# Router top-k: latent tokens searched as two halves on separate partition groups and merged, with the late step order rearranged

A Trainium2 kernel in raw Bass, reviewed for correctness before it was run.

## The reference

~~~python
import math
import jax
import jax.numpy as jnp
from jax import lax
import numpy as np
D_MODEL = 1024
BATCH = 1
SEQ = 128
DEPTH = 1
DEC_BATCH = 1
DEC_SEQ = 512
PAST_LEN = 128
GRID_W = 64
HG_HEADS = 4
HG_DK = 128
HG_DV = 128
HG_CHUNK = 64
DA_HEADS = 4
DA_DQK = 64
DA_DV = 2 * DA_DQK
Q_BLOCK = 128
N_EXPERTS = 16
EC_CAPACITY = 2
D_FF_EXPERT = 1024
ROPE_BASE = 10000.0
EPS = 1e-6
HG_W = HG_HEADS * HG_DK
HG_WV = HG_HEADS * HG_DV
DA_WQK = DA_HEADS * 2 * DA_DQK
DA_WV = DA_HEADS * DA_DV
SPLIT_SIZES = (HG_W, HG_W, HG_W, HG_WV, HG_WV, DA_WQK, DA_WQK, DA_WV, 2 * D_MODEL)
N_IN = sum(SPLIT_SIZES)
kernel_name = 'hybrid_hgrn2_diffattn_ec_moe_diffusion_step'
def rms_norm(x, w):
    xf = x.astype(jnp.float32)
    y = xf * lax.rsqrt(jnp.mean(xf * xf, axis=-1, keepdims=True) + EPS)
    return (y * w.astype(jnp.float32)).astype(x.dtype)
def axial_rope_tables(rows):
    n_freq = DA_DQK // 4
    inv = ROPE_BASE ** (-jnp.arange(n_freq, dtype=jnp.float32) / n_freq)
    row = jnp.repeat(jnp.arange(rows, dtype=jnp.float32), GRID_W)
    col = jnp.tile(jnp.arange(GRID_W, dtype=jnp.float32), rows)
    ang = jnp.stack([row[:, None] * inv, col[:, None] * inv], axis=1)
    return jnp.cos(ang), jnp.sin(ang)
def apply_axial_rope(x, cos, sin):
    B, T, H, M, _ = x.shape
    xr = x.reshape(B, T, H, M, 2, 2, DA_DQK // 4)
    x1, x2 = xr[..., 0, :], xr[..., 1, :]
    c = cos.astype(x.dtype)[None, :, None, None]
    s = sin.astype(x.dtype)[None, :, None, None]
    out = jnp.stack([x1 * c - x2 * s, x2 * c + x1 * s], axis=-2)
    return out.reshape(x.shape)
def hgrn2_scan(q, f, i, s0):
    B, T, H, dk = q.shape
    dv = i.shape[-1]
    nc = T // HG_CHUNK
    def chunks(a):
        return a.astype(jnp.float32).reshape(B, nc, HG_CHUNK, H, a.shape[-1]).transpose(1, 0, 3, 2, 4)
    ff = f.astype(jnp.float32)
    mask = jnp.tril(jnp.ones((HG_CHUNK, HG_CHUNK), dtype=bool))[None, None, :, :, None]
    def step(S, inp):
        qc, lfc, kc, vc = inp
        b = jnp.cumsum(lfc, axis=2)
        inter = jnp.einsum('bhtd,bhde->bhte', qc * jnp.exp(b), S)
        rel = jnp.where(mask, b[:, :, :, None, :] - b[:, :, None, :, :], -jnp.inf)
        attn = jnp.einsum('bhtd,bhtsd,bhsd->bhts', qc, jnp.exp(rel), kc)
        o = inter + jnp.einsum('bhts,bhse->bhte', attn, vc)
        bL = b[:, :, -1]
        S = jnp.exp(bL)[..., None] * S + jnp.einsum('bhsd,bhse->bhde', kc * jnp.exp(bL[:, :, None] - b), vc)
        return S, o
    S, o = lax.scan(step, s0.astype(jnp.float32),
                    (chunks(q), chunks(jnp.log(ff)), chunks(1.0 - ff), chunks(i)))
    o = o.transpose(1, 0, 3, 2, 4).reshape(B, T, H, dv)
    return o, S
def hgrn2_branch(hq, hff, hfb, hi, hg, lb, norm_w, s0):
    B, T, _ = hq.shape
    q = jax.nn.silu(hq).reshape(B, T, HG_HEADS, HG_DK)
    i = hi.reshape(B, T, HG_HEADS, HG_DV)
    def forget(z, lbd):
        f = lbd + (1.0 - lbd) * jax.nn.sigmoid(z.astype(jnp.float32))
        return f.reshape(B, T, HG_HEADS, HG_DK)
    o_f, s_f = hgrn2_scan(q, forget(hff, lb[0]), i, s0[:, 0])
    o_b, s_b = hgrn2_scan(q[:, ::-1], forget(hfb, lb[1])[:, ::-1], i[:, ::-1], s0[:, 1])
    o = rms_norm(o_f + o_b[:, ::-1], norm_w).astype(hq.dtype).reshape(B, T, HG_WV)
    return o * jax.nn.silu(hg), jnp.stack([s_f, s_b], axis=1)
def diff_attention(q, k, v, lam, lam_init, subln_w):
    B, Tq, H, _, d = q.shape
    nb = Tq // Q_BLOCK
    qb = q.reshape(B, nb, Q_BLOCK, H, 2, d).transpose(1, 0, 2, 3, 4, 5)
    scale = d ** -0.5
    def block(qblk):
        s = jnp.einsum('bqhmd,bkhmd->bhmqk', qblk, k, preferred_element_type=jnp.float32) * scale
        p = jax.nn.softmax(s, axis=-1)
        a = p[:, :, 0] - lam * p[:, :, 1]
        return jnp.einsum('bhqk,bkhe->bqhe', a.astype(v.dtype), v)
    o = lax.map(block, qb)
    o = o.transpose(1, 0, 2, 3, 4).reshape(B, Tq, H, DA_DV)
    o = rms_norm(o, subln_w) * (1.0 - lam_init)
    return o.reshape(B, Tq, DA_WV)
def mixer(h, w_in, b_gate, lb, hgrn_norm_w, qk_norm_w, lam, lam_init, subln_w,
          w_bh, w_ba, w_out, ctx_k, ctx_v, s0, rope):
    B, T, _ = h.shape
    split_at = [int(s) for s in np.cumsum(SPLIT_SIZES)[:-1]]
    hq, hff, hfb, hi, hg, dq, dk, dv, gl = jnp.split(h @ w_in, split_at, axis=-1)
    o_h, s_new = hgrn2_branch(hq, hff, hfb, hi, hg, lb, hgrn_norm_w, s0)
    q = rms_norm(dq.reshape(B, T, DA_HEADS, 2, DA_DQK), qk_norm_w[0])
    k = rms_norm(dk.reshape(B, T, DA_HEADS, 2, DA_DQK), qk_norm_w[1])
    v = dv.reshape(B, T, DA_HEADS, DA_DV)
    if rope is None:
        keys, vals = k, v
    else:
        q = rope(q)
        keys = jnp.concatenate([ctx_k.astype(k.dtype), rope(k)], axis=1)
        vals = jnp.concatenate([ctx_v.astype(v.dtype), v], axis=1)
    o_a = diff_attention(q, keys, vals, lam, lam_init, subln_w)
    g = jax.nn.sigmoid((gl + b_gate).astype(jnp.float32)).astype(h.dtype)
    g_h, g_a = jnp.split(g, 2, axis=-1)
    merged = g_h * (o_h @ w_bh) + g_a * (o_a @ w_ba)
    return merged @ w_out, k, v, s_new
def ec_moe(h, router_w, w_gate, w_up, w_down):
    B, T, D = h.shape
    cap = EC_CAPACITY * T // N_EXPERTS
    aff = jax.nn.softmax(jnp.einsum('btd,de->bte', h, router_w, preferred_element_type=jnp.float32), axis=-1)
    gate, idx = lax.top_k(jnp.swapaxes(aff, 1, 2), cap)
    flat = idx.reshape(B, N_EXPERTS * cap)
    xg = jnp.take_along_axis(h, flat[..., None], axis=1).reshape(B, N_EXPERTS, cap, D)
    a = jax.nn.silu(jnp.einsum('becd,edf->becf', xg, w_gate)) * jnp.einsum('becd,edf->becf', xg, w_up)
    y = jnp.einsum('becf,efd->becd', a, w_down) * gate[..., None].astype(h.dtype)
    return jnp.zeros_like(h).at[jnp.arange(B)[:, None], flat].add(y.reshape(B, N_EXPERTS * cap, D))
def trunk_layer(x, mod, norm1_w, norm2_w, mp, moe_p, ctx_k, ctx_v, s0, rope):
    sh1, sc1, g1, sh2, sc2, g2 = jnp.split(mod, 6, axis=-1)
    h = rms_norm(x, norm1_w) * (1.0 + sc1) + sh1
    y, k, v, s_new = mixer(h, *mp, ctx_k, ctx_v, s0, rope)
    x = x + g1 * y
    h = rms_norm(x, norm2_w) * (1.0 + sc2) + sh2
    x = x + g2 * ec_moe(h, *moe_p)
    return x, k, v, s_new
def setup_inputs(seed: int = 0) -> dict:
    key = jax.random.key(seed)
    ks = jax.random.split(key, 26)
    def nrm(k, shape, s):
        return jax.random.normal(k, shape, jnp.float32) * s
    D = D_MODEL
    return {
        'x_prompt': nrm(ks[0], (BATCH, SEQ, D), 1.0),
        'x_sample': nrm(ks[1], (DEC_BATCH, DEC_SEQ, D), 1.0),
        'cache_k': nrm(ks[2], (DEC_BATCH, DEPTH, PAST_LEN, DA_HEADS, 2, DA_DQK), 1.0),
        'cache_v': nrm(ks[3], (DEC_BATCH, DEPTH, PAST_LEN, DA_HEADS, DA_DV), 1.0),
        'state_hgrn': nrm(ks[4], (DEC_BATCH, DEPTH, 2, HG_HEADS, HG_DK, HG_DV), 0.5),
        'c': nrm(ks[5], (DEC_BATCH, D), 1.0),
        'c_ctx': nrm(ks[6], (D,), 1.0),
        'norm1_w': 1.0 + nrm(ks[7], (DEPTH, D), 0.02),
        'norm2_w': 1.0 + nrm(ks[8], (DEPTH, D), 0.02),
        'w_mod': nrm(ks[9], (DEPTH, D, 6 * D), 0.5 * D ** -0.5),
        'b_mod': nrm(ks[10], (DEPTH, 6 * D), 0.02),
        'w_in': nrm(ks[11], (DEPTH, D, N_IN), D ** -0.5),
        'b_gate': nrm(ks[12], (DEPTH, 2 * D), 0.02),
        'hgrn_lb_logits': nrm(ks[13], (2, DEPTH + 1, HG_W), 0.1),
        'hgrn_norm_w': 1.0 + nrm(ks[14], (DEPTH, HG_HEADS, HG_DV), 0.02),
        'qk_norm_w': 1.0 + nrm(ks[15], (DEPTH, 2, DA_DQK), 0.02),
        'diff_lambda': nrm(ks[16], (DEPTH, 4, DA_DQK), 0.1),
        'diff_subln_w': 1.0 + nrm(ks[17], (DEPTH, DA_DV), 0.02),
        'w_branch_hgrn': nrm(ks[18], (DEPTH, HG_WV, D), HG_WV ** -0.5),
        'w_branch_attn': nrm(ks[19], (DEPTH, DA_WV, D), DA_WV ** -0.5),
        'w_out': nrm(ks[20], (DEPTH, D, D), D ** -0.5),
        'router_w': nrm(ks[21], (DEPTH, D, N_EXPERTS), D ** -0.5),
        'w_exp_gate': nrm(ks[22], (DEPTH, N_EXPERTS, D, D_FF_EXPERT), D ** -0.5),
        'w_exp_up': nrm(ks[23], (DEPTH, N_EXPERTS, D, D_FF_EXPERT), D ** -0.5),
        'w_exp_down': nrm(ks[24], (DEPTH, N_EXPERTS, D_FF_EXPERT, D), D_FF_EXPERT ** -0.5),
    }
def reference(x_prompt, x_sample, cache_k, cache_v, state_hgrn, c, c_ctx,
              norm1_w, norm2_w, w_mod, b_mod, w_in, b_gate, hgrn_lb_logits, hgrn_norm_w,
              qk_norm_w, diff_lambda, diff_subln_w, w_branch_hgrn, w_branch_attn, w_out,
              router_w, w_exp_gate, w_exp_up, w_exp_down):
    lb_all = jnp.cumsum(jax.nn.softmax(hgrn_lb_logits.astype(jnp.float32), axis=1), axis=1)
    rows = x_sample.shape[1] // GRID_W
    cos, sin = axial_rope_tables(rows)
    def rope(t):
        return apply_axial_rope(t, cos, sin)
    cond_ctx = jax.nn.silu(c_ctx)[None]
    cond_lat = jax.nn.silu(c)
    s0_ctx = jnp.zeros((x_prompt.shape[0], 2, HG_HEADS, HG_DK, HG_DV), jnp.float32)
    yp, ys = x_prompt, x_sample
    k_list, v_list, s_list = [], [], []
    for l in range(DEPTH):
        lam_init = 0.8 - 0.6 * math.exp(-0.3 * l)
        lv = diff_lambda[l].astype(jnp.float32)
        lam = jnp.exp(jnp.sum(lv[0] * lv[1])) - jnp.exp(jnp.sum(lv[2] * lv[3])) + lam_init
        mp = (w_in[l], b_gate[l], lb_all[:, l], hgrn_norm_w[l], qk_norm_w[l], lam, lam_init,
              diff_subln_w[l], w_branch_hgrn[l], w_branch_attn[l], w_out[l])
        moe_p = (router_w[l], w_exp_gate[l], w_exp_up[l], w_exp_down[l])
        mod_ctx = (cond_ctx @ w_mod[l] + b_mod[l])[:, None, :]
        yp, k_l, v_l, s_l = trunk_layer(yp, mod_ctx, norm1_w[l], norm2_w[l], mp, moe_p,
                                        None, None, s0_ctx, None)
        k_list.append(k_l)
        v_list.append(v_l)
        s_list.append(s_l.astype(x_prompt.dtype))
        mod_lat = (cond_lat @ w_mod[l] + b_mod[l])[:, None, :]
        ys, _, _, _ = trunk_layer(ys, mod_lat, norm1_w[l], norm2_w[l], mp, moe_p,
                                  cache_k[:, l], cache_v[:, l], state_hgrn[:, l], rope)
    new_cache_k = jnp.stack(k_list, axis=1)
    new_cache_v = jnp.stack(v_list, axis=1)
    new_state_hgrn = jnp.stack(s_list, axis=1)
    return (yp, ys, new_cache_k, new_cache_v, new_state_hgrn)
_drawn_inputs = setup_inputs
def setup_inputs(seed=0):
    import zlib
    import numpy as np
    out = dict(_drawn_inputs(seed))
    spreads = {}
    factors = {'cache_k': 3.467,
     'cache_v': 2.863,
     'state_hgrn': 8.0,
     'norm1_w': 3.01,
     'norm2_w': 8.0,
     'b_gate': 8.0,
     'hgrn_norm_w': 8.0,
     'qk_norm_w': 2.776,
     'diff_lambda': 7.664,
     'diff_subln_w': 25.076}
    for name, (base, spread) in spreads.items():
        noise = np.random.default_rng([zlib.crc32(name.encode()), seed]).standard_normal(out[name].shape)
        drawn = base * np.exp(spread * noise) if base else spread * noise
        out[name] = jnp.asarray(drawn.astype(out[name].dtype))
    for name, factor in factors.items():
        out[name] = (out[name] * factor).astype(out[name].dtype)
    return out
~~~

## The kernel before

This version passed the check below.

Parts that the change does not touch are left out, as marked.

~~~python
from contextlib import ExitStack
import concourse.bass as bass
from concourse import mybir
F32 = mybir.dt.float32
F32R = mybir.dt.float32r
U32 = mybir.dt.uint32
U8 = mybir.dt.uint8
I32 = mybir.dt.int32
ALU = mybir.AluOpType
ACT = mybir.ActivationFunctionType
AX_X = mybir.AxisListType.X
P = 128
D = 1024
KD = D // P
NCTX, NLAT, NPAST = 128, 512, 128
T = NCTX + NLAT
NT = T // P
H = 4
DQK = 64
NE = 16
CAP_LAT, CAP_CTX = 2 * NLAT // NE, 2 * NCTX // NE
CAP = CAP_LAT + CAP_CTX
EPS = 1e-6
SCALE = DQK ** -0.5
LAM_INIT = 0.2
LEVELS = 7
C_HQ, C_FF, C_FB, C_HI, C_HG, C_DQ, C_DK, C_DV, C_GL = (512 * i for i in range(9))
TOK = [C_DQ, C_DK, C_DV, C_HI, C_HG]
K_ID, K_MASK, K_RESET, K_SEL, K_COS, K_SIN = 0, 128, 128 + 14 * 64, 1664, 2048, 2304
K_N = K_SIN + 256
M8 = 14 * 64 // 4
K_COLS = 245
def fused_step(nc, A, outs):
    y_prompt, y_sample, new_k, new_v, new_state = outs
    xn_rows = nc.dram_tensor("xn_rows", (T, D), F32, kind="Internal").ap()
    gl_raw = nc.dram_tensor("gl_raw", (16, P, T), F32, kind="Internal").ap()
# ... lines 37 to 39 left out
    with ExitStack() as ctx:
        def sem(name):
            return ctx.enter_context(nc.semaphore(name))
        N_ARENA = 30680
        arena = ctx.enter_context(nc.sbuf_tensor("arena", [P, N_ARENA], F32))[:, :]
# ... lines 45 to 50 left out
        NRAW = 3
        raw = [take(2048) for _ in range(NRAW)]
        o_x = top[0]
        X = take(12544)
# ... lines 55 to 68 left out
        HALF = (slice(0, 64), slice(64, 128))
# ... lines 70 to 136 left out
        QB = part(11264, 1280).rearrange("p (d t) -> p d t", d=2)
# ... lines 138 to 142 left out
        E = [part(4480, 1280).rearrange("p (d t) -> p d t", d=2), part(5760, 1280).rearrange("p (d t) -> p d t", d=2)]
        B_KB, B_BB, B_E = 1280, 3200, (4480, 5760)
        KC = [part(b, 640) for b in (7040, 11264)]
        QC = [part(b, 640) for b in (8320, 10624)]
# ... lines 147 to 150 left out
        SC = part(9600, 768).rearrange("p (d j e) -> p d j e", d=2, j=3)
        SO = part(10368, 256).rearrange("p (d e) -> p d e", d=2)
# ... lines 153 to 158 left out
        sq2 = part(10240, 1024)
        h2 = [part(b, 1024).rearrange("p (k t) -> p k t", k=KD) for b in (9216, 8192)]
        aff = part(11648, NT * NE).rearrange("p (i e) -> p i e", i=NT)
        brow11 = part(11776, 512)
        router = part(11520, 128).rearrange("p (k e) -> p k e", k=8)
        G1 = arena[:, o_vso:o_vso + 2048].rearrange("p (c n) -> p c n", c=2)
        m0 = o_vso + 2560
        vals = arena[:, m0 + 128:m0 + 208]
        idxf = arena[:, m0 + 208:m0 + 288]
        idxu = arena[:, m0 + 288:m0 + 368].bitcast(U32)
        gT = arena[:, m0 + 368:m0 + 384]
        iT = arena[:, m0 + 384:m0 + 400].bitcast(U32)
        gcur = arena[:, m0 + 400:m0 + 402]
        icur = arena[:, m0 + 402:m0 + 404].bitcast(U32)
        iscat = arena[:, m0 + 404:m0 + 405].bitcast(U32)
        iscatc = arena[:, m0 + 405:m0 + 406].bitcast(U32)
        iS = arena[:, m0 + 408:m0 + 424].bitcast(U32)
        iC = arena[:, m0 + 424:m0 + 440].bitcast(U32)
        A2f = arena[:, m0 + 512:m0 + 1152].rearrange("p (k t) -> p k t", k=KD)
        B2f = arena[:, m0 + 1152:m0 + 1792].rearrange("p (k t) -> p k t", k=KD)
        G2 = arena[:, m0 + 1792:m0 + 2816]
        xg = arena[:, m0 + 2816:m0 + 3840]
        aa = arena[:, m0 + 3840:m0 + 4864]
        assert 4864 <= 5120
        work = aa[:, 0:512]
        JOIN = 6
        CTXR = slice(32, 32 + NE)
        CTXC = slice(8 * JOIN, 8 * JOIN + CAP_CTX)
        G2s = G2
        NRE = 6
        eraw = [part(0, 2048), part(2048, 2048), part(4096, 2048)] + raw
        ye = part(6144, 1024)
        xgt = part(7168, 640)
        xgt3 = xgt.rearrange("p (k t) -> p k t", k=KD)
        NHL = 3
        Wh = [ctx.enter_context(nc.sbuf_tensor(f"w_hi{s}", [P, 2048], F32R))[:, :] for s in range(NHL)]
        Wl = [ctx.enter_context(nc.sbuf_tensor(f"w_lo{s}", [P, 2048], F32R))[:, :] for s in range(NHL)]
        act_hi = ctx.enter_context(nc.sbuf_tensor("act_hi", [P, KD, T], F32R))[:, :, :]
        act_lo = ctx.enter_context(nc.sbuf_tensor("act_lo", [P, KD, T], F32R))[:, :, :]
        brow = arena[:, o_vso + 2048:o_vso + 2560]
        yq = [v_hg, arena[:, o_vso + 2560:o_vso + 5120].rearrange("p (i n) -> p i n", i=NT)]
        kctx = yq[1][:, 0, :]
        NEW = 4
        EWh, EWl = (ws + [a[:, 3:, :].rearrange("p k t -> p (k t)")[:, 0:2048]] for ws, a in ((Wh, act_hi), (Wl, act_lo)))
        xh, xl = (w[:, 0, :].rearrange("p (k t) -> p k t", k=KD) for w in (act_hi, act_lo))
        xh1, xl1 = (w[:, 2, :].rearrange("p (k t) -> p k t", k=KD) for w in (act_hi, act_lo))
        ah, al = (w[:, 1, :].rearrange("p (k t) -> p k t", k=KD) for w in (act_hi, act_lo))
        PS = ctx.enter_context(nc.psum_tensor("ps", [P, 4096], F32))[:, :]
        def pair(n):
            return PS[:, 1024 * n:1024 * n + 1024]
        def bank(b):
# ... lines 210 to 218 left out
        USE = {}
# ... lines 220 to 223 left out
        PIECES, RAWNO, SPLITNO, RELEASE = [], {}, {}, {}
# ... lines 225 to 231 left out
        def mod_piece(j, s):
            piece(("mod", j, s), [(0, 512, 4, rows(w_mod, 512 * j, 512, 4 * s, 4))], split=False)
        def mod_pieces(j):
            for s in range(2):
                mod_piece(j, s)
        ITER = [(h, i) for h in range(H) for i in range(NT)]
        NI = len(ITER)
        STEPS = []
        FIRST = (0, 2, 1, 3)
# ... lines 241 to 328 left out
        LEVEL_SPLITS = {(0, 2): ("q", 1), (0, 4): ("gl", 6), (0, 6): ("f", 2), (1, 2): ("q", 2), (2, 0): ("f", 3), (2, 2): ("q", 3), (2, 4): ("gl", 7)}
        for h in range(H):
# ... lines 331 to 376 left out
            if h + 1 < H:
# ... lines 378 to 380 left out
                else:
                    STEPS.append(("mod", 6 + h))
            else:
                STEPS.append(("lo", ("br", 1, 0)))
# ... lines 385 to 393 left out
        LATE = [4, 5, 10, 11]
        for c in range(8):
            if c >= 2:
                STEPS.append(("my", c))
            if c == 3:
                split("br", 0, 1)
            STEPS.append(("mrg", c))
            if c in (1, 4):
                split(*{1: ("br", 1, 1), 4: ("out", 0, 0)}[c])
            STEPS += [("sum", *p) for p in {0: [(4, 0), (4, 1)], 2: [(4, 2)], 3: [(4, 3)], 4: [(5, 0)], 5: [(5, 1)]}.get(c, ())]
        split("out", 0, 1)
        STEPS += [("sum", 5, 2), ("sum", 5, 3), ("modg", 4)]
        split("out", 1, 0)
        STEPS += [("out", 0, 0), ("out", 0, 1), ("modg", 5)]
        split("out", 1, 1)
        LAST = (1, 2, 3, 4, 0)
        for q in range(NT):
            STEPS.append(("ot", q, 0))
            if q == 4:
                STEPS.append(("hT", 3))
            STEPS.append(("ot", q, 1))
            if 2 <= q <= 3:
                STEPS.append(("rt", q - 2))
            if 1 <= q <= 3:
                STEPS.append(("hT", q - 1))
        for j in LATE[2:]:
            mod_pieces(j)
        STEPS += [("rt", 2), ("rt", 3), ("hT", 4), ("aff", 0), ("h2e", 4), ("mod", 10), ("rt", 4), ("g2", 10), ("aff", 1), ("eh",),
                  ("mod", 11), ("top",)]
        def modpair(j):
            return (0, 3, 1, 2)[j] if j < 4 else {5: 3, 6: 0, 7: 3, 8: 3, 9: 1, 10: 0, 11: 0}.get(j, 2)
        def colpair(j):
            return 2 if j == 9 else 3 if j in (6, 7, 8) else modpair(j)
        def opair(h):
            return 0 if h + 1 < H else 3
        def mrow_of(j):
            return mrow2 if j in (2, 3) else mrow
        for st in STEPS:
            k = st[0]
            if k == "mod":
                j = st[1]
                use(("modrow", j), modpair(j))
            elif k == "g2":
                use(("g2", 10), 1)
            elif k == "modg":
                j = st[1]
                use(("g1", j, 0), modpair(j), 1)
                use(("g1", j, 1), modpair(j), 1, 1)
            elif k == "modc":
                if st[1] == 9:
                    use(("modcol", 9), 2, 1, 1)
                else:
# ... lines 446 to 594 left out
        SPLITS = [k for k, _, sp in PIECES if sp]
# ... lines 596 to 602 left out
        GROUP = (slice(1, NT), slice(0, 1))
        GTOK = (slice(P, T), slice(0, P))
        OF_DIR = ((0, 1, 2, 3), (0, 4, 3, 2))
# ... lines 606 to 621 left out
        def _(sp):
# ... lines 623 to 667 left out
            STORES = {("gl", 3): range(0, 4), ("gl", 4): range(4, 8), ("f", 0): range(8, 12), ("q", 0): range(12, 16), ("gl", 5): range(16, 20),
# ... lines 669 to 714 left out
            for n in range(8):
                if n == NRE - NRAW:
                    load(len(PIECES) - 1)
                    sp.wait_ge(s_gath, 16)
                    sp.wait_ge(s_lo, len(SPLITS))
                    sp.wait_ge(*used[("mod", LATE[-1], 1)])
                if n >= NRE:
                    sp.wait_ge(s_el, n - NRE + 1)
# ... lines 723 to 740 left out
        def _(pool):
# ... lines 742 to 784 left out
            def scatter(e):
                g.tensor_copy(iscat[0:CAP_LAT, 0:1], iS[0:CAP_LAT, bass.ds(e, 1)]).then_inc(s_icq, 1)
                g.tensor_copy(iscatc[0:CAP_CTX, 0:1], iC[0:CAP_CTX, bass.ds(e, 1)]).then_inc(s_icq, 1)
                pool.wait_ge(s_icq, 2 * e + 2)
                pool.wait_ge(s_y, e + 1)
                pool.sem_inc(s_go, 1)
                g.indirect_dma_start(out=y_sample[0], out_offset=bass.IndirectOffsetOnAxis(ap=iscat[0:CAP_LAT, 0:1], axis=0),
                                     in_=ye[0:CAP_LAT, :], in_offset=None, compute_op=ALU.add).then_inc(s_scat, 16)
                g.indirect_dma_start(out=y_prompt[0], out_offset=bass.IndirectOffsetOnAxis(ap=iscatc[0:CAP_CTX, 0:1], axis=0),
                                     in_=ye[CAP_LAT:CAP, :], in_offset=None, compute_op=ALU.add).then_inc(s_scat, 16)
                pool.wait_ge(s_scat, 32 * e + 32)
            fetch(iT)
# ... lines 797 to 805 left out
        def _(act):
# ... lines 807 to 815 left out
            def hi(key):
# ... lines 817 to 820 left out
                a.activation(hl(key)[0][:, 0:w], rawv(key)[:, 0:w], ACT.Copy).then_inc(s_hi, 1)
            def evac(dst, key, func=ACT.Copy, src=None, **kw):
                filled(act, key)
                release(a.activation(dst, src, func, **kw), key)
# ... lines 825 to 837 left out
            for n, st in enumerate(STEPS):
# ... lines 839 to 941 left out
                elif k == "prep":
# ... lines 943 to 946 left out
                    for d in range(2):
                        for c in range(NT):
                            tok, end = slice(P * c, P * c + P), P * c + (P - 1 if d == 0 else 0)
                            ins = a.activation(E[0][:, d, tok], bb[:, d, tok], ACT.Exp, scale=-1.0, bias=bb[:, d, end:end + 1])
                    ins.then_inc(s_ebl2, 1)
# ... lines 952 to 955 left out
                elif k == "kT":
                    h = st[1]
                    for d in range(2):
                        evac(kTs[:, d, 0:512], ("kT", h, d), src=bank(6 + d))
                elif k == "sqr":
                    h = st[1]
# ... lines 962 to 965 left out
                elif k == "oTe":
                    h = st[1]
                    evac(oh[:, h, :], ("oT", h), src=pair(opair(h))[:, 0:T], scale=hnw[:, h:h + 1])
                elif k == "glv":
                    _, c, b = st
# ... lines 971 to 979 left out
                    if kt < 4:
                        act.wait_ge(free[opair(kt)], USE["oT", kt][2])
                    a.activation(act_hi[:, kt, :], (oh, oa)[kt // 4][:, kt % 4, :], ACT.Copy).then_inc(s_oth, 1)
                elif k == "mrg":
                    act.wait_ge(s_gin[st[1]], 16)
                    a.activation(gate[:, st[1]::8, :], gate[:, st[1]::8, :], ACT.Sigmoid).then_inc(s_sig, 1)
                    if st[1] == 7:
                        filled(act, ("my", 7))
                        filled(act, ("my", 6))
                        act.wait_ge(s_mg, 8)
                        for c in range(8):
                            a.activation(act_hi[:, c, :], mg[:, c, :], ACT.Copy).then_inc(s_mgh, 1)
                elif k == "ot" and st[2] == 1:
                    q = st[1]
                    act.wait_ge(s_x1, NT + q + 1)
                    if q:
                        act.wait_ge(s_sq2, q)
                    a.activation(sq2, x1[:, LAST[q], :], ACT.Square, accum_out=ss2[:, LAST[q]:LAST[q] + 1]).then_inc(s_sq2, 1)
                elif k == "aff":
                    g = st[1]
                    act.wait_ge(free[2], USE[("logits", g)][2])
                    a.activation(aff[:, GROUP[g], :], aff[:, GROUP[g], :], ACT.Exp).then_inc(s_re, 1)
                    if g == 0:
                        act.wait_ge(s_work, 1)
                        evac(work[0:NE, :], ("affT", 0), src=bank(2)[0:NE, :])
                elif k == "h2e":
                    q = st[1]
                    filled(act, ("hT", q))
                    act.wait_ge(s_rt, q - 1)
                    for kt in range(KD):
                        ins = a.activation(h2[q % 2][:, kt, :], pair(USE["hT", q][0])[:, P * kt:P * kt + P], ACT.Identity,
                                           scale=A2[:, kt, 0:1], bias=modc[:, 24 + kt, 0:1])
                    release(ins, ("hT", q))
                elif k == "eh":
                    filled(act, ("ot", NT - 1))
                    for n in range(3):
                        ehi_first(n)
            def xhi(e, to=xh):
                act.wait_ge(s_xgf, e + 1)
                a.activation(to, xgt3, ACT.Copy).then_inc(s_xgh, 1)
            def ahi(e):
                act.wait_ge(s_aT, e + 1)
                a.activation(ah, xpsum, ACT.Copy).then_inc(s_ahi, 1)
            def silu(e):
                act.wait_ge(s_eu, e * 12)
                act.wait_ge(s_aT, e)
                a.activation(aa[0:CAP, :], pair(0)[0:CAP, :], ACT.Silu).then_inc(s_silu, 1)
            def body(e, last=False):
                for j in range(12):
# ... lines 1029 to 1039 left out
            for b, made, sig in ((0, s_x0f, s_x0h), (1, s_xgf, s_xgh)):
                act.wait_ge(made, 1)
                a.activation(xh[:, 4 * b:4 * b + 4, :], xgt3[:, 4 * b:4 * b + 4, :], ACT.Copy).then_inc(sig, 1)
            evac(G2s[0:CAP, 512:1024], ("g2", 11), src=bank(5)[0:CAP, :])
            for n in range(3, 8):
                ehi_first(n)
                if n == 6:
                    act.wait_ge(s_eu, 4)
                    a.activation(aa[0:CAP, :], pair(0)[0:CAP, :], ACT.Silu).then_inc(s_silu, 1)
            xhi(1, xh1)
            body(1)
# ... lines 1051 to 1060 left out
        def _(dve):
# ... lines 1062 to 1078 left out
            def norm_x(t):
                dve.wait_ge(s_r1, t + 1)
                v.tensor_scalar(xt[t % 4], xt[t % 4], rs1[:, t:t + 1], None, ALU.mult).then_inc(s_xn, 1)
                own(s_xn)
            def norm_x2(t):
# ... lines 1084 to 1086 left out
                i = LAST[t]
                v.tensor_scalar(xn2[t % 2], x1[:, i, :], rs2[:, i:i + 1], None, ALU.mult).then_inc(s_xn2, 1)
                own(s_xn2)
            def sum_q(g, i):
                dve.wait_ge(s_sqq, 5 * g + i + 1)
                v.tensor_reduce(ssq[:, 5 * g + i, :], sqq.rearrange("p (g e) -> p g e", g=8), AX_X, ALU.add).then_inc(s_rdq, 1)
                own(s_rdq)
            def norm_q(g, i):
# ... lines 1095 to 1115 left out
                link(v.tensor_tensor(z5[:, :, :, 1, :], q5[:, :, :, 0, :], s5[:, :, :, 1, :].broadcast_to([P, 8, 2, 16]), ALU.mult))
                v.tensor_tensor(y, y, zr, ALU.add).then_inc(s_qr, 1)
                own(s_qr)
            def da_max(n):
                nk = 640 if ITER[n][1] else 128
                for m in range(2):
                    filled(dve, ("s", n, m))
                    link(v.tensor_reduce(mx[:, m:m + 1], pair(m)[:, 0:nk], AX_X, ALU.max))
                v.tensor_scalar(nm[n % 2], mx, -SCALE, None, ALU.mult).then_inc(s_nm, 1)
                own(s_nm)
            def da_comb(n):
# ... lines 1127 to 1132 left out
                p0, p1 = (q[:, 0:nk] for q in pm[n % 2])
                v.scalar_tensor_tensor(out=p0, in0=p1, scalar=mix, in1=p0, op0=ALU.mult, op1=ALU.add).then_inc(s_A, 1)
                own(s_A)
            def da_norm(n):
# ... lines 1137 to 1171 left out
            def weighted(j, part):
# ... lines 1173 to 1176 left out
                if part == 0 and j == 5:
                    for b in range(2):
                        dve.wait_ge(s_gst[b], 16 * 16)
                landed(dve, ("mod", j, s))
                w = rawv(("mod", j, s)).rearrange("p (k n) -> p k n", k=4)
                for kk in (k0, k0 + 1):
                    kt = 4 * s + kk
                    for c in range(2):
                        out, by = wsum[j][:, c, :], cond[:, kt, c:c + 1]
                        if kt == 0:
                            ins = v.tensor_scalar(out, w[:, kk, :], by, None, ALU.mult)
                        else:
                            ins = v.scalar_tensor_tensor(out=out, in0=w[:, kk, :], scalar=by, in1=out, op0=ALU.mult, op1=ALU.add)
                        if kk == 3 and c == 1:
                            ins.then_inc(s_sum, 1)
# ... lines 1192 to 1194 left out
                if part == 3 and j < 9:
                    dve.wait_ge(s_brow, 16 * (j - 3))
                    for c in range(2):
                        ins = v.tensor_tensor(wsum[j][0:1, c, :], wsum[j][0:1, c, :], brow[0:1, :], ALU.add)
                        if c == 0:
                            link(ins)
                    ins.then_inc(s_bias, 1)
                    own(s_bias)
            def residual(key, src, i, n_, nh):
                filled(dve, key)
                y = yt[n_ % 2]
                release(v.tensor_tensor(y, src, G1[:, min(i, 1), 512 * nh:512 * nh + 512], ALU.mult), key)
                read(key)
                xx = x1[:, i, 512 * nh:512 * nh + 512]
                v.tensor_tensor(xx, xx, y, ALU.add).then_inc(s_x1, 1)
                own(s_x1)
            def modulate_2(q):
                c = min(LAST[q], 1)
                key = ("hT", q)
                if q >= 2:
                    dve.wait_ge(s_rt, q - 1)
                h2_, pr = h2[q % 2], USE[key][0]
                filled(dve, key)
                release(v.tensor_tensor(h2_, pair(pr).rearrange("p (k t) -> p k t", k=KD), A2[:, :, c:c + 1].broadcast_to([P, KD, P]),
                                        ALU.mult), key)
                read(key)
                v.tensor_tensor(h2_, h2_, modc[:, 24:32, c:c + 1].broadcast_to([P, KD, P]), ALU.add).then_inc(s_h2, 1)
                own(s_h2)
            def best(r):
                n_ = CTXR.stop if JOIN <= r < JOIN + CAP_CTX // 8 else NE
                w, at_ = work[0:n_, :], slice(8 * r, 8 * r + 8)
                m8 = vals[0:n_, at_]
                link(v.max(m8, w))
                link(v.max_index(idxu[0:n_, at_], m8, w))
                if r + 1 < CAP_LAT // 8:
                    link(v.match_replace(w, m8, w, -1.0))
            v.memset(cond_row[:, 16:46], 0.0).then_inc(s_pick, 1)
            dve.wait_ge(s_small, 32)
            v.tensor_reduce(pick, ident.rearrange("p (j n) -> p n j", j=4)[:, 0:2, :], AX_X, ALU.add).then_inc(s_pick, 1)
            link(v.tensor_tensor(lbs, lbl[:, :, 0, :], lbl[:, :, 1, :], ALU.max))
            link(v.tensor_tensor(lbt[:, :, 0, :], lbl[:, :, 0, :], lbs, ALU.subtract))
            v.tensor_tensor(lbt[:, :, 1, :], lbl[:, :, 1, :], lbs, ALU.subtract).then_inc(s_lbt, 1)
            own(s_lbt)
            norm_x(0)
            def prepare_lambda():
                dve.wait_ge(s_late, 80)
                dve.wait_ge(s_pick, 2)
                for tok, c in ((slice(0, CAP_LAT), 1), (slice(CAP_LAT, CAP), 0)):
                    link(v.tensor_copy(sel[:, 2, tok], pick[:, c:c + 1].broadcast_to([P, tok.stop - tok.start])))
                m32 = mask32.rearrange("p (d l j) -> p d l j", d=2, l=LEVELS)
                for lv in range(1, LEVELS):
                    for x, r in enumerate(HALF):
                        src = m32[r, :, lv, 32 * x:32 * x + 32].rearrange("p d (g b) -> p d g b", b=64 >> lv)
                        link(v.tensor_copy(natural(masks[r, lv - 1, :], lv, True), src))
                link(v.tensor_tensor(ident64, ident[:, 0:64], ident[:, 64:128], ALU.add))
                v4 = lamv.rearrange("p (a b) e -> p a b e", b=2)
                link(v.tensor_tensor(lamp, v4[:, :, 0, :], v4[:, :, 1, :], ALU.mult))
                v.tensor_reduce(lam[:, 0:2], lamp, AX_X, ALU.add).then_inc(s_lame, 1)
                own(s_lame)
            def modulate(kt):
                for c, tok in ((1, slice(P, T)), (0, slice(0, P))):
                    ins = v.tensor_scalar(xnT[:, kt, tok], xnT[:, kt, tok], A1[:, kt, c:c + 1], modc[:, kt, c:c + 1], ALU.mult, ALU.add)
                    if c:
                        link(ins)
# ... lines 1259 to 1264 left out
            for n, st in enumerate(STEPS):
# ... lines 1266 to 1268 left out
                elif k == "modv" or k == "modc" and st[1] not in (6, 7, 8):
# ... lines 1270 to 1272 left out
                    release(v.tensor_tensor(modc[:, 4 * j:4 * j + 4, :], src, bcol[:, 4 * j:4 * j + 4].unsqueeze(2).broadcast_to([P, 4, 2]),
                                            ALU.add), ("modcol", j))
                    read(("modcol", j))
                    if j in (2, 3):
# ... lines 1277 to 1308 left out
                elif k == "da":
                    n_ = st[1]
                    if n_ == -1:
                        v.tensor_scalar(subln8, subln, 1.0 - LAM_INIT, None, ALU.mult).then_inc(s_tbl, 1)
                        own(s_tbl)
                        da_max(0)
# ... lines 1315 to 1320 left out
                        link(v.tensor_tensor(lb, lbt[:, :, 0, :], lbs, ALU.mult))
                        v.tensor_scalar(oml, lb, -1.0, 1.0, ALU.mult, ALU.add).then_inc(s_lbr, 1)
                        own(s_lbr)
                    if 0 <= n_ < NI:
# ... lines 1325 to 1329 left out
                elif k == "kb":
# ... lines 1331 to 1333 left out
                    dve.wait_ge(s_fa, 2 * (h + 1))
                    v.tensor_scalar(Kb, Fb, -1.0, 1.0, ALU.mult, ALU.add).then_inc(s_f, 1)
                    own(s_f)
                elif k == "q":
                    h = st[1]
                    dve.wait_ge(s_ln, h + 1)
                    link(v.tensor_tensor_scan(bb[:, 0, :], reset, Fb[:, 0, :], 0.0, ALU.mult, ALU.add))
                    v.tensor_tensor_scan(bb[:, 1, ::-1], reset, Fb[:, 1, ::-1], 0.0, ALU.mult, ALU.add).then_inc(s_scan, 1)
                    own(s_scan)
                elif k == "pre":
                    h = st[1]
                    if h:
                        filled(dve, ("U", h - 1, 1))
                    v.tensor_tensor(Fb[:, 0, :], Kb[:, 0, :], Kb[:, 1, :], ALU.add).then_inc(s_ksum, 1)
                    own(s_ksum)
                    sub(h, 0)
# ... lines 1350 to 1373 left out
                elif k == "prep2":
                    h = st[1]
                    dve.wait_ge(s_eb, h + 1)
                    dve.wait_ge(s_st0, 32)
                    v.tensor_tensor(QB[:, :, P:T], qh[:, P:T].unsqueeze(1).broadcast_to([P, 2, NLAT]), E[1][:, :, P:T], ALU.mult).then_inc(s_qb, 1)
                    own(s_qb)
                elif k == "states":
# ... lines 1381 to 1383 left out
                    for d in range(2):
                        filled(dve, ("U", h, d))
                        U = bank(4 + d).rearrange("p (s e) -> p s e", s=4)
# ... lines 1387 to 1398 left out
                elif k == "sqr":
                    h = st[1]
                    dve.wait_ge(s_sq5, h + 1)
                    v.tensor_reduce(ss5, og[h].rearrange("p (c e) -> p c e", c=NT), AX_X, ALU.add).then_inc(s_rd5, 1)
                    own(s_rd5)
                elif k == "sqg":
# ... lines 1405 to 1418 left out
                elif k == "mrg":
# ... lines 1420 to 1431 left out
                    for b in ("mx", "my"):
                        dve.wait_ge(free[USE[(b, c)][0]], USE[(b, c)][2])
                    v.tensor_tensor(mg[:, c, :], mt[0], mt[1], ALU.add).then_inc(s_mg, 1)
                    own(s_mg)
                    if c == 7:
# ... lines 1437 to 1446 left out
                elif k == "ot" and st[2] == 1:
                    q = st[1]
                    if q == 0:
                        v.memset(work[0:CTXR.stop, :], -1.0).then_inc(s_work, 1)
                        own(s_work)
                        dve.wait_ge(free[modpair(5)], USE[("g1", 5, 1)][2])
                    if q == 4:
                        modulate_2(3)
                    residual(("ot", q), bank(q % 2), LAST[q], NT + q, 1)
                    if 1 <= q <= 3:
                        modulate_2(q - 1)
                    norm_x2(q)
                elif k == "aff":
                    g = st[1]
                    sl, n_ = GROUP[g], GROUP[g].stop - GROUP[g].start
                    logits = bank(4 + g)[:, 0:n_ * NE].rearrange("p (i e) -> p i e", i=n_)
                    filled(dve, ("logits", g))
                    link(v.tensor_reduce(rmx[:, sl], logits, AX_X, ALU.max))
                    release(v.tensor_tensor(aff[:, sl, :], logits, rmx[:, sl].unsqueeze(2).broadcast_to([P, n_, NE]), ALU.subtract),
                            ("logits", g))
                    read(("logits", g))
                    dve.wait_ge(s_re, g + 1)
                    link(v.tensor_reduce(rzz[:, sl], aff[:, sl, :], AX_X, ALU.add))
                    link(v.reciprocal(rrz[:, sl], rzz[:, sl]))
                    v.tensor_tensor(aff[:, sl, :], aff[:, sl, :], rrz[:, sl].unsqueeze(2).broadcast_to([P, n_, NE]), ALU.mult).then_inc(s_aff, 1)
                    own(s_aff)
                    if g == 0:
                        dve.wait_ge(free[1], USE[("affT", 0)][2])
                        for r in range(4):
                            best(r)
                    else:
                        for r in range(4, JOIN):
                            best(r)
                elif k == "top":
                    filled(dve, ("affT", 1))
                    release(v.tensor_copy(work[CTXR, 0:P], bank(3)[0:NE, 0:P]), ("affT", 1))
                    read(("affT", 1))
                    for r in range(JOIN, CAP_LAT // 8):
                        best(r)
                    link(v.tensor_copy(idxf[CTXR, CTXC], idxu[CTXR, CTXC]))
                    v.tensor_copy(idxf[0:NE, 0:CAP_LAT], idxu[0:NE, 0:CAP_LAT]).then_inc(s_gi, 1)
                    own(s_gi)
                    filled(dve, ("gi",))
                    lat, ctx_ = slice(0, CAP_LAT), slice(CAP_LAT, CAP)
                    v.tensor_scalar(iT[lat, :], pair(3)[lat, NE:2 * NE], float(NCTX), None, ALU.add).then_inc(s_gt, 1)
                    own(s_gt)
                    v.tensor_copy(iT[ctx_, :], bank(7)[0:CAP_CTX, 0:NE]).then_inc(s_gt, 1)
                    own(s_gt)
                    link(v.tensor_copy(gT[lat, :], pair(3)[lat, 0:NE]))
                    v.tensor_copy(gT[ctx_, :], bank(7)[0:CAP_CTX, NE:2 * NE]).then_inc(s_gt, 1)
                    own(s_gt)
                    v.tensor_copy(iC[0:CAP_CTX, :], bank(7)[0:CAP_CTX, 0:NE]).then_inc(s_gt, 1)
                    own(s_gt)
                    v.tensor_copy(iS[lat, :], pair(3)[lat, NE:2 * NE]).then_inc(s_gt, 1)
                    own(s_gt)
                    for dst, src in ((A2f, A2), (B2f, modc[:, 24:32, :])):
                        link(v.tensor_copy(dst[:, :, 0:CAP_LAT], src[:, :, 1:2].broadcast_to([P, KD, CAP_LAT])))
                        link(v.tensor_copy(dst[:, :, CAP_LAT:CAP], src[:, :, 0:1].broadcast_to([P, KD, CAP_CTX])))
            def elo(sl, ready, slot):
                dve.wait_ge(s_eh, ready)
                v.tensor_tensor(EWl[sl], eraw[slot], EWh[sl].bitcast(F32), ALU.subtract).then_inc(s_el, 1)
            def xmod(e):
                dve.wait_ge(s_xgT, e + 1)
                v.tensor_tensor(xgt3, xpsum, A2f, ALU.mult).then_inc(s_xgm, 1)
                dve.wait_ge(s_xgm, e + 1)
                v.tensor_tensor(xgt3, xgt3, B2f, ALU.add).then_inc(s_xgf, 1)
                dve.wait_ge(s_xgf, e + 1)
            def xlo(e, to=(xh, xl)):
                dve.wait_ge(s_xgh, e + 1)
                v.tensor_tensor(to[1], xgt3, to[0].bitcast(F32), ALU.subtract).then_inc(s_xgl, 1)
            def hidden(e, up_made):
                dve.wait_ge(s_silu, e + 1)
                dve.wait_ge(s_eu, up_made)
                v.tensor_tensor(aa[0:CAP, :], aa[0:CAP, :], pair(1)[0:CAP, :], ALU.mult).then_inc(s_a, 1)
            def alo(e):
                dve.wait_ge(s_ahi, e + 1)
                v.tensor_tensor(al, xpsum, ah.bitcast(F32), ALU.subtract).then_inc(s_alo, 1)
            def yout(e, pr=2, first=False):
                dve.wait_ge(s_eu, min(e * 12 + 20, 12 * NE) if isinstance(e, int) else e * 12 + 20)
                if not first:
                    dve.wait_ge(s_scat, 32 * e)
                v.scalar_tensor_tensor(out=ye[0:CAP, :], in0=pair(pr)[0:CAP, :], scalar=gT[0:CAP, bass.ds(e, 1)], in1=G2[0:CAP, :],
                                       op0=ALU.mult, op1=ALU.mult).then_inc(s_y, 1)
            def body(e, first=False, second=False, last=False):
                for j in range(12):
                    elo(j % NEW, e * 12 + (j - 3), (j + 2) % NRE)
                    if j == 1 and first:
                        hidden(0, 8)
                    if j == 3:
                        alo(e - 1)
                    if j == 4 and not first:
                        yout(e - 2, first=second)
                    if j == 9 and not last:
                        xmod(e + 1)
# ... lines 1541 to 1547 left out
            for b, times, made in ((0, s_x0m, s_x0f), (1, s_xgm, s_xgf)):
                k4 = slice(4 * b, 4 * b + 4)
                v.tensor_tensor(xgt3[:, k4, :], xpsum[:, k4, :], A2f[:, k4, :], ALU.mult).then_inc(times, 1)
                dve.wait_ge(times, 1)
                v.tensor_tensor(xgt3[:, k4, :], xgt3[:, k4, :], B2f[:, k4, :], ALU.add).then_inc(made, 1)
            dve.wait_ge(s_xgf, 1)
            for b, rounded, made in ((0, s_x0h, s_x0l), (1, s_xgh, s_xgl)):
# ... lines 1555 to 1574 left out
        def _(pe):
# ... lines 1576 to 1669 left out
            for n, st in enumerate(STEPS):
# ... lines 1671 to 1684 left out
                elif k == "modc" and st[1] == 9:
                    pe.wait_ge(s_late, 80)
                    begin(pe, ("modcol", 9))
                    pe.wait_ge(*used[("mod", 9, 1)])
                    for q in range(4):
                        for c in range(2):
# ... lines 1691 to 1793 left out
                elif k == "o":
# ... lines 1795 to 1799 left out
                    for c in range(NT):
                        tok = slice(P * c, P * c + P)
                        ins = t.matmul(pair(opair(h))[:, tok], attn[:, tok], v_hg[:, c, hs], start=True, stop=c == 0)
                        if c:
                            for d in range(2):
                                j = c - 1 if d == 0 else 4 - c
                                S = state0[:, d, h, :] if j == 0 else SC[:, d, j - 1, :]
# ... lines 1807 to 1857 left out
                elif k == "rt":
# ... lines 1859 to 1862 left out
                    if q == 4:
                        pe.wait_ge(free[USE["hT", 4][0]], USE["hT", 4][2])
                    else:
                        pe.wait_ge(s_h2, q + 1)
# ... lines 1867 to 1880 left out
                elif k == "top":
                    pe.wait_ge(s_gi, 1)
                    begin(pe, ("gi",))
                    idn, idc = ident[0:NE, 0:NE], ident[CTXR, CTXR]
# ... lines 1885 to 1887 left out
                    wrote(t.transpose(bank(7)[0:CAP_CTX, NE:2 * NE], vals[CTXR, CTXC], idc), ("gi",))
            def turn_x(e, first=False):
                pe.wait_ge(s_gath, (e + 1) * 16)
                for q in range(KD):
# ... lines 1892 to 1902 left out
            def turn_a(e):
# ... lines 1904 to 1906 left out
                ins.then_inc(s_aT, 1)
            def body(e, first=False, last=False):
                for j in range(12):
                    m, q = j // 4, j % 4
# ... lines 1911 to 1920 left out
                    if j == 8:
                        pe.wait_ge(s_alo, e)
                        if first:
                            pe.wait_ge(free[2], USE["g2", 11][2])
                        else:
                            pe.wait_ge(s_y, e - 1)
# ... lines 1927 to 1953 left out
_INS = ['x_prompt', 'x_sample', 'cache_v', 'state_hgrn', 'w_mod', 'b_mod', 'w_in', 'diff_lambda', 'w_branch_hgrn', 'w_branch_attn', 'w_out', 'router_w', 'w_exp_gate', 'w_exp_up', 'w_exp_down']
_OUTS = [((1, 128, 1024), 'float32'), ((1, 512, 1024), 'float32'), ((1, 1, 128, 4, 2, 64), 'float32'),
# ... lines 1956 to 1993 left out
def kernel(**inputs):
# ... lines 1995 to 2000 left out
    for name in _INS:
        a = _np.ascontiguousarray(inputs[name])
        arrays[f"in_{name}_dram"] = a
        A[name] = nc.dram_tensor(f"in_{name}_dram", a.shape, _mybir.dt.from_np(a.dtype), kind="ExternalInput").ap()
# ... lines 2005 to 2007 left out
    for name, a in laid.items():
        arrays[name + "_dram"] = a
        A[name] = nc.dram_tensor(name + "_dram", a.shape, F32, kind="ExternalInput").ap()
    outs = []
    for i, (shape, dtype) in enumerate(_OUTS):
        dt = _mybir.dt.from_np(_np.dtype(dtype))
        outs.append(nc.dram_tensor(f"out_{i}_dram", shape, dt, kind="ExternalOutput").ap())
# ... lines 2015 to 2018 left out
~~~

## The change

The 64-of-512 expert selection is a long serial chain of VectorE max, max_index and match_replace rounds. The change puts the two 256-token halves on partitions 0–15 and 32–47, so that each round scans half as many columns, and moves the context rows to partitions 64–79. The two sorted lists of 64 are then merged by reversing the second, comparing elementwise, and taking the larger value and its index. ScalarE and VectorE each bring one half of the transposed affinities out of PSUM, and the context affinity step moves ahead of the late modulation matmuls.

~~~diff
--- before.py
+++ after.py
@@ -179,11 +179,15 @@
         G2 = arena[:, m0 + 1792:m0 + 2816]
         xg = arena[:, m0 + 2816:m0 + 3840]
         aa = arena[:, m0 + 3840:m0 + 4864]
         assert 4864 <= 5120
-        work = aa[:, 0:512]
+        work = aa[:, 0:NLAT // 2]
+        second, second_at = aa[0:NE, 256:256 + CAP_LAT], aa[0:NE, 320:320 + CAP_LAT]
+        later = aa[0:NE, 384:384 + CAP_LAT // 4].bitcast(U8)
         JOIN = 6
-        CTXR = slice(32, 32 + NE)
+        LATR = (slice(0, NE), slice(32, 32 + NE))
+        CTXR = slice(64, 64 + NE)
+        HL = NLAT // 2
         CTXC = slice(8 * JOIN, 8 * JOIN + CAP_CTX)
         G2s = G2
         NRE = 6
         eraw = [part(0, 2048), part(2048, 2048), part(4096, 2048)] + raw
@@ -417,9 +421,9 @@
             if 1 <= q <= 3:
                 STEPS.append(("hT", q - 1))
         for j in LATE[2:]:
             mod_pieces(j)
-        STEPS += [("rt", 2), ("rt", 3), ("hT", 4), ("aff", 0), ("h2e", 4), ("mod", 10), ("rt", 4), ("g2", 10), ("aff", 1), ("eh",),
+        STEPS += [("rt", 2), ("rt", 3), ("hT", 4), ("aff", 0), ("h2e", 4), ("rt", 4), ("aff", 1), ("mod", 10), ("g2", 10), ("eh",),
                   ("mod", 11), ("top",)]
         def modpair(j):
             return (0, 3, 1, 2)[j] if j < 4 else {5: 3, 6: 0, 7: 3, 8: 3, 9: 1, 10: 0, 11: 0}.get(j, 2)
         def colpair(j):
@@ -1000,9 +1004,9 @@
                     act.wait_ge(free[2], USE[("logits", g)][2])
                     a.activation(aff[:, GROUP[g], :], aff[:, GROUP[g], :], ACT.Exp).then_inc(s_re, 1)
                     if g == 0:
                         act.wait_ge(s_work, 1)
-                        evac(work[0:NE, :], ("affT", 0), src=bank(2)[0:NE, :])
+                        evac(work[LATR[0], :], ("affT", 0), src=bank(2)[0:NE, 0:HL])
                 elif k == "h2e":
                     q = st[1]
                     filled(act, ("hT", q))
                     act.wait_ge(s_rt, q - 1)
@@ -1220,9 +1224,9 @@
                 read(key)
                 v.tensor_tensor(h2_, h2_, modc[:, 24:32, c:c + 1].broadcast_to([P, KD, P]), ALU.add).then_inc(s_h2, 1)
                 own(s_h2)
             def best(r):
-                n_ = CTXR.stop if JOIN <= r < JOIN + CAP_CTX // 8 else NE
+                n_ = CTXR.stop if JOIN <= r < JOIN + CAP_CTX // 8 else LATR[1].stop
                 w, at_ = work[0:n_, :], slice(8 * r, 8 * r + 8)
                 m8 = vals[0:n_, at_]
                 link(v.max(m8, w))
                 link(v.max_index(idxu[0:n_, at_], m8, w))
@@ -1470,8 +1474,10 @@
                     link(v.reciprocal(rrz[:, sl], rzz[:, sl]))
                     v.tensor_tensor(aff[:, sl, :], aff[:, sl, :], rrz[:, sl].unsqueeze(2).broadcast_to([P, n_, NE]), ALU.mult).then_inc(s_aff, 1)
                     own(s_aff)
                     if g == 0:
+                        filled(dve, ("affT", 0))
+                        link(v.tensor_copy(work[LATR[1], :], bank(2)[0:NE, HL:NLAT]))
                         dve.wait_ge(free[1], USE[("affT", 0)][2])
                         for r in range(4):
                             best(r)
                     else:
@@ -1482,10 +1488,15 @@
                     release(v.tensor_copy(work[CTXR, 0:P], bank(3)[0:NE, 0:P]), ("affT", 1))
                     read(("affT", 1))
                     for r in range(JOIN, CAP_LAT // 8):
                         best(r)
-                    link(v.tensor_copy(idxf[CTXR, CTXC], idxu[CTXR, CTXC]))
-                    v.tensor_copy(idxf[0:NE, 0:CAP_LAT], idxu[0:NE, 0:CAP_LAT]).then_inc(s_gi, 1)
+                    first, first_at = vals[LATR[0], 0:CAP_LAT], idxf[LATR[0], 0:CAP_LAT]
+                    link(v.tensor_copy(idxf[0:CTXR.stop, 0:CAP_LAT], idxu[0:CTXR.stop, 0:CAP_LAT]))
+                    link(v.tensor_scalar(second_at, idxf[LATR[1], 0:CAP_LAT][:, ::-1], float(HL), None, ALU.add))
+                    link(v.tensor_copy(second, vals[LATR[1], 0:CAP_LAT][:, ::-1]))
+                    link(v.tensor_tensor(later, second, first, ALU.is_gt))
+                    link(v.copy_predicated(first_at, later, second_at))
+                    v.tensor_tensor(first, first, second, ALU.max).then_inc(s_gi, 1)
                     own(s_gi)
                     filled(dve, ("gi",))
                     lat, ctx_ = slice(0, CAP_LAT), slice(CAP_LAT, CAP)
                     v.tensor_scalar(iT[lat, :], pair(3)[lat, NE:2 * NE], float(NCTX), None, ALU.add).then_inc(s_gt, 1)
~~~

## The check

The check is the build for the chip, then a run in the instruction-level simulator with its race detector on. The run must end, and the outputs must be finite and agree with the reference within bounds. The ways it can end:

A. it passes
B. a data race: two accesses to the same memory (SBUF, PSUM or DRAM) that nothing orders, a PSUM bank conflict among them
C. a semaphore race: a wait that different increments can meet, or an increment or clear that is not ordered with a wait and can change what the wait sees
D. deadlock or hang: instructions wait on each other for ever, whether the build finds the cycle, the simulator stops, or the run times out
E. NaN or inf turns up in an output or on the way
F. wrong values: finite, but they differ from the reference by more than the check allows
G. a read of memory that was never written or still holds another tile's data, or an access out of bounds
H. the build refuses the kernel: no space, an operand or instruction that the hardware rules do not allow, or a check of the builder such as low-precision accumulation
I. the chip stops the program with an error

## The review, before the run

**Least trusted place: the two readers of `bank(2)`.** PE writes the latent affinity transpose to `bank(2)[0:NE, 0:512]` under key `("affT", 0)`.

- ScalarE runs `evac(work[LATR[0], :], ("affT", 0), src=bank(2)[0:NE, 0:HL])`. It is gated by `s_work`, already reached, and by the fill.
- VectorE now runs `filled(dve, ("affT", 0))` and at once `v.tensor_copy(work[LATR[1], :], bank(2)[0:NE, HL:NLAT])`.
- The wait that would put VectorE behind ScalarE, `dve.wait_ge(free[1], USE[("affT", 0)][2])`, comes after the copy.

Both engines are therefore released by the same fill and read the same 2 KiB bank in the same quadrant, partitions 0–15. Each read covers 256 columns and lasts a few hundred nanoseconds, so they overlap almost surely. The Trainium skill's PSUM page says two engines on one bank and quadrant collide even when both only read and their columns are disjoint. Elsewhere in the visible code a bank has one reader, or its readers are chained; `alo`, for example, waits on `s_ahi` before reading `xpsum`. The bytes are disjoint and neither access writes PSUM, so a byte-level detector would stay silent. A bank-level one would report this pair.

**Reuse of `bank(2)`.** Only ScalarE's evacuation releases the key, so `free[1]` does not cover VectorE's read. The next writer of that bank appears to be `("g2", 10)`, which now follows `("aff", 1)` on PE. The context transpose needs the second `s_aff` increment, and VectorE issues that after its linked copy. This hazard is closed if the hidden PE code waits on it.

**Deadlock.** `("g2", 10)` shares pair 1 with `("affT", 1)`, which VectorE releases only at the start of `"top"`. PE stalls there until `best(5)` ends. This would be circular only if VectorE evacuated `g2 10` or the row of `mod 11` before `"top"`. The visible `g2 11` evacuation is on ScalarE. The visible VectorE branches show no such step, but some lines are hidden, so a small risk remains. ScalarE's `aff 1` needs `rt 4`, which needs `h2e 4`, and that is earlier on ScalarE.

**Work rows.** The memset covers `work[0:80, 0:256]` and completes through `own(s_work)`. Rows 16–31 and 48–63 stay at -1. The copy into rows 32–47 is linked, and rows 0–15 are covered by the `free[1]` wait before `best(0)`. Context rows are filled before `best(6)`, when `n_` becomes 80. Safe.

**Unwritten reads.** `tensor_copy(idxf[0:80, 0:64], idxu[0:80, 0:64])` reads rows 48–79, columns 0–47, which no round wrote. That storage lies inside the earlier `yq[1]` (`kctx`), which held key data on all 128 partitions. The uint32 values convert to finite floats, and PE needs only `[0:16, 0:64]` and `[CTXR, CTXC]`. Harmless.

**Merge.** For two descending lists, `max(first[i], second[63-i])` gives exactly the top 64 of the union. `second_at` adds 256 to the local index. `later` uses strict `is_gt`, so a tie keeps the lower token. The index is chosen before `first` is overwritten, and each step is linked. Output order may differ, but value and index stay paired and the scatter adds by index.

**Layout.** `second`, `second_at` and `later` occupy columns 256–319, 320–383 and 384–399 of `aa`, disjoint from `work`. Sixteen floats give the 64 mask bytes. Two-input VectorE ops all start at partition 0. Partition starts 32 and 64 are quadrant starts, and `ident[CTXR, CTXR]` is still an identity block. Later Silu writes to `aa` follow `s_gi` through the gather and matmuls.

**Semaphores.** `s_gi` still rises once. VectorE's `affT 1` release follows its wait for the `affT 0` release, so increments of `free[1]` stay ordered.

Chances: A 38%, B 48%, C 1%, D 6%, E 1%, F 2%, G 2%, H 1%, I 1%.

Forecast: B.

## The result

The version failed with a data race.

~~~text
PsumBankConflict: PSUM bank conflict (core 0): Activation READ(ps) and the earlier DVE READ(ps) both use PSUM bank 2, partitions 0-31, and nothing orders them: the earlier instruction is DVE instruction #626 and engine Activation is only synchronized with DVE instructions through #625. Two engines may not access one 2048-byte PSUM bank within the same 32-partition quadrant at the same time, reads included and whether or not their bytes overlap (here partitions 0-15 on DVE and 0-15 on Activation): the bank is one single-ported RAM per partition and the hardware does not arbitrate. On trn2 the NEFF runs to completion and NRT reports TRAINIUM_NC_ERROR_TYPE_PSUM_COLLISION (NRT_EXEC_COMPLETED_WITH_ERR, code 1004), a colliding read can return corrupted data and a colliding Activation or DVE write is mostly dropped; measured for every pairing of a PE write, an Activation read or write and a DVE read or write in one block, clean across quadrants and across banks. Order the two with a semaphore wait, or put them on different banks. (neuron-cc's scheduler fences such pairs, in a pass concourse does not run; Tile serializes the accesses to each PSUM bank.)
Prior Instruction I-3543 : DVE TensorCopy wait:S[psum_full1]>=96 out=[dt.float32@arena_set+1006848:[[30680, 16], [1, 256]]] in=[dt.float32@ps_set+1280:[[4096, 16], [1, 256]]]  update:S[s_v]++1
Current Instruction I-1643 : ACT Activation wait:S[psum_full1]>=96 out=[dt.float32@arena_set+25088:[[30680, 16], [1, 256]]] in=[dt.float32@ps_set+1024:[[4096, 16], [1, 256]], 0, 1, 0] func=ActivationFunctionType.Copy  update:S[psum_free1]++1
~~~

## The repair

A later version passed the same check. Against the failing version:

~~~diff
--- before.py
+++ after.py
@@ -999,19 +999,21 @@
                     if q:
                         act.wait_ge(s_sq2, q)
                     a.activation(sq2, x1[:, LAST[q], :], ACT.Square, accum_out=ss2[:, LAST[q]:LAST[q] + 1]).then_inc(s_sq2, 1)
                 elif k == "aff":
                     g = st[1]
                     act.wait_ge(free[2], USE[("logits", g)][2])
                     a.activation(aff[:, GROUP[g], :], aff[:, GROUP[g], :], ACT.Exp).then_inc(s_re, 1)
                     if g == 0:
                         act.wait_ge(s_work, 1)
-                        evac(work[LATR[0], :], ("affT", 0), src=bank(2)[0:NE, 0:HL])
+                        filled(act, ("affT", 0))
+                        a.activation(work[LATR[0], :], bank(2)[0:NE, 0:HL], ACT.Copy)
+                        release(a.activation(work[LATR[1], :], bank(2)[0:NE, HL:NLAT], ACT.Copy), ("affT", 0))
                 elif k == "h2e":
                     q = st[1]
                     filled(act, ("hT", q))
                     act.wait_ge(s_rt, q - 1)
                     for kt in range(KD):
                         ins = a.activation(h2[q % 2][:, kt, :], pair(USE["hT", q][0])[:, P * kt:P * kt + P], ACT.Identity,
                                            scale=A2[:, kt, 0:1], bias=modc[:, 24 + kt, 0:1])
                     release(ins, ("hT", q))
                 elif k == "eh":
@@ -1469,20 +1471,18 @@
                     release(v.tensor_tensor(aff[:, sl, :], logits, rmx[:, sl].unsqueeze(2).broadcast_to([P, n_, NE]), ALU.subtract),
                             ("logits", g))
                     read(("logits", g))
                     dve.wait_ge(s_re, g + 1)
                     link(v.tensor_reduce(rzz[:, sl], aff[:, sl, :], AX_X, ALU.add))
                     link(v.reciprocal(rrz[:, sl], rzz[:, sl]))
                     v.tensor_tensor(aff[:, sl, :], aff[:, sl, :], rrz[:, sl].unsqueeze(2).broadcast_to([P, n_, NE]), ALU.mult).then_inc(s_aff, 1)
                     own(s_aff)
                     if g == 0:
-                        filled(dve, ("affT", 0))
-                        link(v.tensor_copy(work[LATR[1], :], bank(2)[0:NE, HL:NLAT]))
                         dve.wait_ge(free[1], USE[("affT", 0)][2])
                         for r in range(4):
                             best(r)
                     else:
                         for r in range(4, JOIN):
                             best(r)
                 elif k == "top":
                     filled(dve, ("affT", 1))
                     release(v.tensor_copy(work[CTXR, 0:P], bank(3)[0:NE, 0:P]), ("affT", 1))
~~~

## Which parts matter

Each of these was run through the same check:

- only the part of the repair at lines 1008 to 1008 (from `evac(work[LATR[0], :], ("affT", 0), src=bank(2)[0:NE, 0:HL])`) of the failing version: failed with a data race, as before
- only the part of the repair at lines 1478 to 1479 (from `filled(dve, ("affT", 0))`) of the failing version: gave wrong values ("output 0 (1, 128, 1024): relative error 7.538e-06 (under 2e-2 is asked for); farthest at (0, 71, 728): 22.557655334472656 for 22.555538177490234 / output 1 (1, 512, 1024): relative error 6.554e-01 (under 2e-2 is asked for); farthest at (0, 500, 127): 0.9614289999008179 for -159.61965942382812 / output 2 (1, 1, 128, 4, 2, 64): relative error 6.383e-07 (under 2e-2 is asked for); farthest at (0, 0, 2, 3, 1, 43): -2.1608290672302246 for -2.1608409881591797")

## Why

**The fault.** PE transposes the latent affinities into `bank(2)[0:NE, 0:512]` under the key `("affT", 0)`. After the change, two engines read that bank:

- ScalarE: `evac(work[LATR[0], :], ("affT", 0), src=bank(2)[0:NE, 0:HL])`
- VectorE: `link(v.tensor_copy(work[LATR[1], :], bank(2)[0:NE, HL:NLAT]))`, right after `filled(dve, ("affT", 0))`

Both wait for the same thing. The tool prints `wait:S[psum_full1]>=96` on both instructions. That wait orders each reader after PE, but not one reader after the other.

The line that would put VectorE behind ScalarE, `dve.wait_ge(free[1], USE[("affT", 0)][2])`, stands after the copy. ScalarE raises that semaphore with its own read (`update:S[psum_free1]++1`). Nothing makes ScalarE wait for the copy either: the tool says Activation is synchronized with DVE only through #625, and the copy is #626.

**The addresses.** A bank is 512 fp32 columns, so bank 2 starts at column 1024. ScalarE reads `ps_set+1024`, 256 columns on 16 partitions. VectorE reads `ps_set+1280`, also 256 columns on 16 partitions. The bytes are disjoint, but both ranges lie in columns 1024–1535, which is bank 2, and in partitions 0–31, which is one quadrant. The rule goes by bank and quadrant and counts reads, hence the conflict.

In the version before, ScalarE alone evacuated all 512 columns of this bank. VectorE took the result from `work`, after the `free[1]` wait.

**The repair.** It makes ScalarE the only reader again. VectorE's `filled` and `tensor_copy` go away. ScalarE waits for the fill once, copies `0:HL` into `work[LATR[0], :]` and then `HL:NLAT` into `work[LATR[1], :]`, with `release` on the second copy. The existing `free[1]` wait before `best(0)` now stands behind the evacuation of both halves. The count stays at one release.

The runs of the parts divide the work:

- With only the ScalarE part, VectorE still reads bank 2, and the run failed with a data race as before.
- With only the VectorE lines removed, no race was reported, but nothing fills `work[LATR[1], :]`. It keeps the -1.0 of `v.memset(work[0:CTXR.stop, :], -1.0)`. The second list is then all -1.0, the merge always keeps the first, and no latent token from 256 upward can be chosen.

The second result fits that account. Output 1 is off by 6.554e-01, farthest at token 500, while output 0 is right to 7.538e-06.

So removing VectorE's read cures the conflict, and the ScalarE copies keep the values right. This is a cure and not a silenced check, because the two-engine access no longer exists.

**What has nothing to do with it.** The repair leaves the merge with `later` and `copy_predicated`, the move of the context rows to partition 64, the buffers carved from `aa` and the new step order untouched. That version passes.

**Not settled.** Moving the `free[1]` wait above VectorE's copy would also order the two reads (not run). VectorE's read would then come after the release, so the next writer of the bank would need its own ordering behind that read. The printed lines do not show whether it has one.

## On a chip

Yes, whenever the two reads overlap in time, which one shared release makes likely although no run above measures it. The Trainium skill's PSUM page reports that ScalarE and VectorE reads of one bank and quadrant, disjoint columns included, raise a collision error, with status 1004 at the end of the run, and mostly return wrong data. Here that could corrupt the affinities from which the experts' tokens are chosen.

## The review in hindsight

The review named the exact pair and chose the right letter. The deciding step was to list what each reader of `bank(2)` waits for: "Both engines are therefore released by the same fill". It had also noticed that the `free[1]` wait "comes after the copy". The tool confirms both, with `psum_full1>=96` on each instruction.

It also applied the rule at the level of bank and quadrant instead of bytes, so disjoint columns did not close the suspicion. What remained was doubt whether the detector goes by bytes or by banks, which probably accounts for much of the 38% on a pass. The check's own letter B counts a PSUM bank conflict as a data race, so the text already pointed to banks.

The remark that the reads "overlap almost surely" was not needed for the report, which rests on missing order and not on timing. The deadlock risk that it left open did not appear in the repaired version, which keeps the new step order and passes. That version also keeps the `idxu` copy and the merge, which the review had judged harmless and exact.

## What to carry to other kernels

When the evacuation of one PSUM bank is split between ScalarE and VectorE, check for a semaphore wait from one reader to the other; a shared wait on the producing matmul or transpose does not order them. Compare bank and 32-partition quadrant, not bytes: two engines' unordered reads of disjoint columns in the same bank and quadrant still conflict. When one reader is taken out, check that another engine still fills the buffer it wrote, since removing only the copy here left half the candidates at the memset value.
